# Two-layer adaptive-norm network: HGRN with short convolution, Mamba-style SSD, squared-ReLU MLPs

A Trainium2 kernel in Tile, and a series of changes to it. Each change is traced through the code, then its result is given.

The kernel keeps the activations `x` in SBUF as 8 planes of 1024 prompt tokens and 8 samples, and carries them through an even mixer, an MLP, an odd mixer and a second MLP. `need` loads one weight unit by DMA and splits it into `hi` and `lo` float32r parts, and `mm3` issues three matmuls per 128-deep product into one PSUM bank, which the scalar and vector engines empty. The 96 columns of `mod`, which hold shifts, scales and gates, are made in 24 chunks of four columns: four before the even mixer, eight between its parts and twelve after it. Working tiles come from tagged pools such as 16 `t2` slots, 4 `whi` and 4 `wlo` slots and 4 `h16` slots; a slot is taken at the first write and given up after the last access. The order between engines follows from the order in which the code reads and writes each tile.

## The inputs

The reference program's inputs, by name, type and shape:

~~~text
x_prompt: float32 [1, 1024, 1024]
x_sample: float32 [8, 1, 1024]
c_prompt: float32 [1, 1024]
c_sample: float32 [8, 1024]
state_hgrn: float32 [1, 8, 4, 128, 128]
state_shortconv: float32 [1, 8, 2, 512]
state_ssm: float32 [1, 8, 32, 64, 128]
state_mconv: float32 [1, 8, 3, 3072]
ada_w: float32 [2, 1024, 6144]
ada_b: float32 [2, 6144]
norm_mix: float32 [2, 1024]
norm_mlp: float32 [2, 1024]
norm_final: float32 [1024]
w_in_even: float32 [1, 1024, 3584]
hgrn_lb: float32 [2, 512]
hgrn_gnorm: float32 [1, 128]
sc_w: float32 [1, 3, 512]
w_out_even: float32 [1, 1024, 1024]
w_in_odd: float32 [1, 1024, 5152]
mconv_w: float32 [1, 4, 3072]
mconv_b: float32 [1, 3072]
dt_bias: float32 [1, 32]
a_log: float32 [1, 32]
d_skip: float32 [1, 32]
m_norm: float32 [1, 2048]
w_out_odd: float32 [1, 2048, 1024]
mlp_w1: float32 [2, 1024, 4096]
mlp_w2: float32 [2, 4096, 1024]
~~~

## The kernel

This version passes the check below.

~~~python
from contextlib import ExitStack
import concourse.bass as bass
import concourse.tile as tile
from concourse import mybir
from concourse._compat import with_exitstack
F32 = mybir.dt.float32
F32R = mybir.dt.float32r
I32 = mybir.dt.int32
AF = mybir.ActivationFunctionType
ALU = mybir.AluOpType
P = 128
D = 1024
KT = 8
T = 1024
NS = 8
TT = T + NS
EPS = 1e-6
NFF = 32
BLK = ((0, 512, 512), (512, 256, 256), (768, 264, 256))
HALF_BLKS = ((0,), (1, 2))
HALF_N = (512, 520)
W2 = 528
_V = {}
_n = 0
for _name, _w in (("adab", 96), ("nmix", 16), ("nmlp", 16), ("nfin", 8), ("lb", 8), ("gn", 1), ("scw", 12),
                  ("mcw", 96), ("mcb", 24), ("mnorm", 16), ("dtb", 1), ("alog", 1), ("dskip", 16)):
    _V[_name] = (_n, _w)
    _n += _w
NV = _n
CM = {"ident": (0, 128), "cmask": (128, 128), "dmask": (256, 128), "sel": (384, 16)}
NCM = 400
def unit_order():
    o = []
    head = lambda h: [("e", 8 + h), ("e", 4 + h), ("e", h), ("e", 12 + h)]
    o += head(0) + head(1) + head(2) + [("eo", 0), ("eo", 1)] + head(3)
    o += [("e", 20), ("e", 24), ("e", 21), ("e", 25), ("eo", 2), ("eo", 3), ("e", 16), ("e", 17)]
    o += [("e", 22), ("e", 26), ("e", 23), ("e", 27), ("eo", 4), ("eo", 5), ("e", 18), ("e", 19), ("eo", 6), ("eo", 7)]
    for l in range(2):
        if l == 1:
            for hf in range(2):
                o += odd_half_order()
        for c in range(NFF // 2):
            o += [(f"w1{l}", 2 * c), (f"w1{l}", 2 * c + 1), (f"w2{l}", 2 * c), (f"w2{l}", 2 * c + 1)]
    return o
def odd_half_order():
    bcx = lambda g: [("o", 32 + g), ("o", 36 + g)] + [("o", 16 + 4 * g + m) for m in range(4)]
    z = lambda g: [("o", 4 * g + m) for m in range(4)]
    out = lambda g: [("oo", 4 * g + m) for m in range(4)]
    o = [("dt", 0)] + bcx(0) + bcx(1) + z(0) + bcx(2) + out(0) + z(1) + bcx(3) + out(1) + z(2) + z(3) + out(2) + out(3)
    return o
@with_exitstack
def kernel_body(ctx: ExitStack, tc: tile.TileContext, A: dict):
    nc = tc.nc
    V, S, PE, G = nc.vector, nc.scalar, nc.tensor, nc.gpsimd
    cst = ctx.enter_context(tc.tile_pool(name="cst", bufs=1))
    big = ctx.enter_context(tc.tile_pool(name="big", bufs=1))
    wp = ctx.enter_context(tc.tile_pool(name="wp", bufs=1))
    tp = ctx.enter_context(tc.tile_pool(name="tp", bufs=1))
    ps = ctx.enter_context(tc.tile_pool(name="ps", bufs=1, space=bass.MemoryType.PSUM))
    dr = ctx.enter_context(tc.tile_pool(name="dr", bufs=1, space=bass.MemoryType.DRAM))
    def t2(w=W2, dtype=F32):
        t = tp.tile([P, W2], dtype, name="t2", tag="t2", bufs=16)
        return t[:, :w]
    def dtt_(w=136):
        t = tp.tile([P, 136], F32, name="dtr", tag="dtr", bufs=5)
        return t[:, :w]
    def sm(w):
        t = tp.tile([P, 64], F32, name="sm", tag="sm", bufs=6)
        return t[:, :w]
    def pg():
        return ps.tile([P, 512], F32, name="pg", tag="pg", bufs=4)
    def psm():
        return ps.tile([P, 512], F32, name="psm", tag="psm", bufs=4)
    def dma(out, in_):
        nc.sync.dma_start(out=out, in_=in_)
    cv = cst.tile([P, NV], F32, name="cv")
    cm = cst.tile([P, NCM], F32, name="cm")
    ct = cst.tile([P, KT, 32], F32, name="ct")
    dma(ct, A["cT"])
    dma(cv, A["cvec"])
    dma(cm, A["cmat"])
    def vec(name, i=0, w=1):
        o = _V[name][0]
        return cv[:, o + i:o + i + w]
    ident = cm[:, 0:128]
    cmask = cm[:, 128:256]
    dmask = cm[:, 256:384].bitcast(I32)
    sel = cm[:, 384:384 + 16]
    ones = cst.tile([P, P], F32, name="ones")
    V.memset(ones, 1.0)
    epst = cst.tile([P, 1], F32, name="epst")
    V.memset(epst, EPS)
    x = big.tile([P, KT, TT], F32, name="x")
    mod = cst.tile([P, 96, 9], F32, name="mod")
    S.activation(ct, ct, AF.Silu)
    ada_n = [0]
    def ada_chunk(idx):
        pt = psm()
        for r in range(4):
            for kk in range(2):
                k = 2 * r + kk
                j = k % 4
                raw = wp.tile([P, 512], F32, name="raw", tag="raw", bufs=4)
                dma(raw, A["ada"][idx * 4 + r][:, kk * 512:kk * 512 + 512])
                PE.matmul(pt[32 * j:32 * j + 32], ct[:, k], raw,
                          start=k < 4, stop=k >= 4, tile_position=(0, 32 * j))
        st = t2(512)
        S.copy(st, pt)
        pm = psm()
        pmv = pm[:, 0:64].rearrange("p (a b) -> p a b", b=16)
        for q in range(4):
            PE.matmul(pmv[:, q, :], st[:, q * P:q * P + P], sel, start=True, stop=True)
        i0 = idx * 4
        V.tensor_add(mod[:, i0:i0 + 4, :], pmv[:, :, 0:9], vec("adab", i0, 4).unsqueeze(2).broadcast_to([P, 4, 9]))
    def ada_more(n):
        for _ in range(n):
            if ada_n[0] < 24:
                ada_chunk(ada_n[0])
                ada_n[0] += 1
    def mi(l, comp):
        return l * 48 + comp * 8
    def make_amod(l, comp, nname):
        a = cst.tile([P, KT, 9], F32, name=f"am_{nname}{l}")
        i = mi(l, comp)
        V.tensor_scalar(a, mod[:, i:i + 8, :], -0.5, -0.5, op0=ALU.mult, op1=ALU.add)
        V.tensor_mul(a, a, vec(nname, l * 8, 8).unsqueeze(2).broadcast_to([P, 8, 9]))
        return a
    order = unit_order()
    wpos = [0]
    def need(kind, idx):
        i = wpos[0]
        assert order[i] == (kind, idx), (i, order[i], kind, idx)
        wpos[0] += 1
        hi = wp.tile([P, 1024], F32R, name="whi", tag="whi", bufs=4)
        lo = wp.tile([P, 1024], F32R, name="wlo", tag="wlo", bufs=4)
        for q in range(2):
            c = slice(512 * q, 512 * q + 512)
            raw = wp.tile([P, 512], F32, name="raw", tag="raw", bufs=4)
            dma(raw, A["W"][WIDX[(kind, idx)]][:, c])
            S.copy(hi[:, c], raw)
            V.tensor_sub(lo[:, c], raw, hi[:, c].bitcast(F32))
        return hi, lo
    WIDX = {}
    for u in order:
        if u not in WIDX:
            WIDX[u] = len(WIDX)
    def mm3(pt, trip):
        n = len(trip)
        for i, (wh, wl, xh, xl) in enumerate(trip):
            PE.matmul(pt, wh, xh, start=i == 0, stop=False)
            PE.matmul(pt, wh, xl, start=False, stop=False)
            PE.matmul(pt, wl, xh, start=False, stop=i == n - 1)
    def new_h(hf):
        n = HALF_N[hf]
        hh = big.tile([P, KT, n], F32R, name="hh", tag="h16", bufs=4, padded_shape=[P, KT, 520])
        hl = big.tile([P, KT, n], F32R, name="hl", tag="h16", bufs=4, padded_shape=[P, KT, 520])
        return hh, hl
    H = [None, None]
    def hsl(k, b):
        hf = 0 if b == 0 else 1
        s, n, _ = BLK[b]
        o = 0 if b < 2 else 256
        return H[hf][0][:, k, o:o + n], H[hf][1][:, k, o:o + n]
    def gemm_h(unit, b):
        s, n, _ = BLK[b]
        pt = pg()
        hi, lo = unit
        mm3(pt[:, :n], [(hi[:, k * P:k * P + P], lo[:, k * P:k * P + P]) + hsl(k, b) for k in range(KT)])
        return pt[:, :n]
    def newton(ss, n, cnt):
        l = t2(n)
        S.activation(l, ss, AF.Ln, bias=epst, scale=1.0 / cnt)
        S.activation(l, l, AF.Exp, scale=-0.5)
        v = t2(n)
        S.activation(v, ss, AF.Identity, bias=epst, scale=1.0 / cnt)
        q = t2(n)
        S.activation(q, l, AF.Square)
        V.tensor_mul(q, q, v)
        V.scalar_tensor_tensor(l, q, 3.0, l, op0=ALU.subtract, op1=ALU.mult)
        return l
    class Norm:
        def __init__(self, b):
            self.b, self.acc, self.prev = b, None, None
        def add(self, m):
            s, n, _ = BLK[self.b]
            if self.acc is None:
                self.acc = t2(n)
                S.activation(self.acc, x[:, m, s:s + n], AF.Square)
            else:
                q = t2(n)
                S.activation(q, x[:, m, s:s + n], AF.Square)
                V.tensor_add(self.acc, self.acc, q)
        def rstd(self):
            s, n, _ = BLK[self.b]
            pt = psm()
            PE.matmul(pt[:, :n], ones, self.acc, start=True, stop=True)
            return newton(pt[:, :n], n, D)
        def finish(self, am, shi):
            s, n, npr = BLK[self.b]
            r = self.rstd()
            hf = 0 if self.b == 0 else 1
            o = 0 if self.b < 2 else 256
            hh, hl = H[hf]
            for k in range(KT):
                q = t2(npr)
                V.scalar_tensor_tensor(q, x[:, k, s:s + npr], am[:, k, 0:1], r[:, :npr], op0=ALU.mult, op1=ALU.mult)
                hs = hh[:, k, o:o + npr]
                S.activation(hs, q, AF.Identity, bias=mod[:, shi + k, 0:1])
                V.scalar_tensor_tensor(hl[:, k, o:o + npr], q, mod[:, shi + k, 0:1], hs.bitcast(F32),
                                       op0=ALU.add, op1=ALU.subtract)
            if npr < n:
                q = sm(64).rearrange("p (k b) -> p k b", b=NS)
                V.tensor_mul(q, x[:, :, T:TT], r[:, npr:n].unsqueeze(1).broadcast_to([P, KT, NS]))
                V.tensor_mul(q, q, am[:, :, 1:9])
                V.tensor_add(q, q, mod[:, shi:shi + 8, 1:9])
                hs = hh[:, :, o + npr:o + n]
                S.copy(hs, q)
                V.tensor_sub(hl[:, :, o + npr:o + n], q, hs.bitcast(F32))
    class Resid:
        def __init__(self, gi):
            self.gi = gi
            self.acc = tp.tile([P, KT, NS], F32, name="racc", tag="racc", bufs=2)
            V.memset(self.acc, 0.0)
        def add(self, m, b, pt):
            s, n, npr = BLK[b]
            V.scalar_tensor_tensor(x[:, m, s:s + npr], pt[:, :npr], mod[:, self.gi + m, 0:1], x[:, m, s:s + npr],
                                   op0=ALU.mult, op1=ALU.add)
            if npr < n:
                V.tensor_add(self.acc[:, m, :], pt[:, npr:n], self.acc[:, m, :])
        def fin_sample(self, m):
            V.tensor_mul(self.acc[:, m, :], self.acc[:, m, :], mod[:, self.gi + m, 1:9])
            V.tensor_add(x[:, m, T:TT], x[:, m, T:TT], self.acc[:, m, :])
    def out_proj(units, srcs, res, blks, last=None):
        def one(m, b):
            n = BLK[b][1]
            pt = pg()
            mm3(pt[:, :n], [(u[0][:, m * P:m * P + P], u[1][:, m * P:m * P + P]) + s(b) for u, s in zip(units, srcs)])
            res.add(m, b, pt[:, :n])
        if last is None:
            for m in range(KT):
                for b in blks:
                    one(m, b)
        else:
            for b in blks:
                nm = Norm(b)
                for m in range(KT):
                    one(m, b)
                    if BLK[b][2] < BLK[b][1]:
                        res.fin_sample(m)
                    nm.add(m)
                last(nm)
    FW = 1040
    def new_ff():
        return (tp.tile([P, FW], F32R, name="ffh", tag="ffh", bufs=2), tp.tile([P, FW], F32R, name="ffl", tag="ffl", bufs=2))
    def ff_src(ff):
        return lambda b: (ff[0][:, BLK[b][0]:BLK[b][0] + BLK[b][1]], ff[1][:, BLK[b][0]:BLK[b][0] + BLK[b][1]])
    def split_to(hi, lo, src):
        S.copy(hi, src)
        V.tensor_sub(lo, src, hi.bitcast(F32))
    def mlp(l, res, last):
        def first(u, ff, b):
            s, n, _ = BLK[b]
            pt = gemm_h(u, b)
            r = t2(n)
            S.activation(r, pt, AF.Relu)
            V.scalar_tensor_tensor(r, pt, 0.0, r, op0=ALU.max, op1=ALU.mult)
            split_to(ff[0][:, s:s + n], ff[1][:, s:s + n], r)
        NCH = NFF // 2
        for c in range(NCH):
            us = [need(f"w1{l}", 2 * c), need(f"w1{l}", 2 * c + 1)]
            ffs = [new_ff(), new_ff()]
            if c == 0:
                for b in range(3):
                    for u, ff in zip(us, ffs):
                        first(u, ff, b)
            else:
                for u, ff in zip(us, ffs):
                    for b in range(3):
                        first(u, ff, b)
            u2 = [need(f"w2{l}", 2 * c), need(f"w2{l}", 2 * c + 1)]
            out_proj(u2, [ff_src(f) for f in ffs], res, (0, 1, 2), last if c == NCH - 1 else None)
    lbt = cst.tile([P, 4], F32, name="lbt")
    lbo = cst.tile([P, 4], F32, name="lbo")
    def hgrn_consts():
        e = sm(8)
        mx = sm(4)
        V.tensor_max(mx, vec("lb", 0, 4), vec("lb", 4, 4))
        V.tensor_sub(e[:, 0:4], vec("lb", 0, 4), mx)
        V.tensor_sub(e[:, 4:8], vec("lb", 4, 4), mx)
        S.activation(e, e, AF.Exp)
        V.tensor_add(mx, e[:, 0:4], e[:, 4:8])
        V.reciprocal(mx, mx)
        V.tensor_mul(lbt, e[:, 4:8], mx)
        V.tensor_scalar(lbo, lbt, -1.0, 1.0, op0=ALU.mult, op1=ALU.add)
    gnh = cst.tile([P, 1], F32, name="gnh")
    scs = cst.tile([P, 4, NS, 2], F32, name="scs")
    scp_o = cst.tile([P, 4, 2], F32, name="scp_o")
    scs_o = cst.tile([P, 4, NS, 2], F32, name="scs_o")
    def evac_copy(hf, unit, func=None, dst=None):
        t = t2(HALF_N[hf]) if dst is None else dst
        for b in HALF_BLKS[hf]:
            n = BLK[b][1]
            o = 0 if b < 2 else 256
            pt = gemm_h(unit, b)
            if func is None:
                S.copy(t[:, o:o + n], pt)
            else:
                S.activation(t[:, o:o + n], pt, func)
        return t
    def head_v(h, hf, st):
        vt = evac_copy(hf, st["u_v"])
        pt = psm()
        for sb in range(4):
            PE.transpose(pt[:, sb * P:sb * P + P], vt[:, sb * P:sb * P + P], ident)
        vn = t2(512)
        V.tensor_copy(vn, pt)
        st["vn", hf] = vn
        if hf == 1:
            vd = dr.tile([NS, P], F32, name="vd", tag="vd", bufs=2)
            dma(vd.rearrange("b p -> p b"), vt[:, 512:520])
            vb = [t2(512), t2(512)]
            for q in range(2):
                dma(vb[q], vd[4 * q:4 * q + 4].rearrange("(o b) p -> o (b p)", o=1).broadcast_to([P, 512]))
            st["vb"] = vb
    def head_f(h, hf, st):
        n = HALF_N[hf]
        f = evac_copy(hf, st["u_f"], AF.Sigmoid)
        V.tensor_scalar(f, f, lbo[:, h:h + 1], lbt[:, h:h + 1], op0=ALU.mult, op1=ALU.add)
        k = t2(n)
        V.tensor_scalar(k, f, -1.0, 1.0, op0=ALU.mult, op1=ALU.add)
        if hf == 1:
            fs = sm(16)
            V.tensor_copy(fs[:, 0:8], f[:, 512:520])
            V.tensor_copy(fs[:, 8:16], k[:, 512:520])
            st["fs"] = fs
        S.activation(f[:, :512], f[:, :512], AF.Ln)
        Bc = t2(512)
        for sb in range(4):
            c = slice(sb * P, sb * P + P)
            V.tensor_tensor_scan(Bc[:, c], ones, f[:, c], 0.0, op0=ALU.mult, op1=ALU.add)
        B4 = Bc.rearrange("p (a t) -> p a t", t=P)
        B8 = Bc.rearrange("p (a t) -> p a t", t=64)
        k4 = k[:, :512].rearrange("p (a t) -> p a t", t=P)
        dec = sm(4)
        S.activation(dec, B4[:, :, P - 1], AF.Exp)
        e = t2(512)
        e4 = e.rearrange("p (a t) -> p a t", t=P)
        V.tensor_sub(e4, B4[:, :, P - 1:P].broadcast_to([P, 4, P]), B4)
        S.activation(e, e, AF.Exp)
        V.tensor_mul(e, e, k[:, :512])
        pt = psm()
        for sb in range(4):
            PE.transpose(pt[:, sb * P:sb * P + P], e[:, sb * P:sb * P + P], ident)
        kn = t2(512)
        S.copy(kn, pt)
        dm = t2(512)
        V.tensor_sub(dm.rearrange("p (a t) -> p a t", t=64), B8, B8[:, :, 31:32].broadcast_to([P, 8, 64]))
        kd = t2(512)
        S.activation(kd, dm, AF.Exp, scale=-1.0)
        V.tensor_mul(kd, kd, k[:, :512])
        xx = t2(512)
        xx4 = xx.rearrange("p (a t) -> p a t", t=P)
        V.tensor_sub(xx4[:, :, 0:64], B4[:, :, 63:64].broadcast_to([P, 4, 64]), B4[:, :, 0:64])
        V.tensor_sub(xx4[:, :, 64:P], B4[:, :, 64:P], B4[:, :, 63:64].broadcast_to([P, 4, 64]))
        S.activation(xx, xx, AF.Exp)
        V.tensor_mul(xx4[:, :, 0:64], xx4[:, :, 0:64], k4[:, :, 0:64])
        st["f", hf] = (Bc, dec, kn, dm, kd, xx)
        pd = psm()
        for sb in range(4):
            PE.matmul(pd[:, sb * P:sb * P + P], kn[:, sb * P:sb * P + P], st["vn", hf][:, sb * P:sb * P + P],
                      start=True, stop=True)
        Ss = []
        Sh = t2(512)
        for sb in range(4):
            Ss.append(st.get("S"))
            Sn = Sh[:, sb * P:sb * P + P]
            if Ss[-1] is None:
                V.tensor_copy(Sn, pd[:, 0:P])
            else:
                V.scalar_tensor_tensor(Sn, Ss[-1], dec[:, sb:sb + 1], pd[:, sb * P:sb * P + P],
                                       op0=ALU.mult, op1=ALU.add)
            st["S"] = Sn
        st["Ss", hf] = Ss
        if hf == 1:
            dma(A["o_hgp"][h], st["S"])
    def head_q(h, hf, st):
        n = HALF_N[hf]
        q = evac_copy(hf, st["u_q"])
        Bc, dec, kn, dm, kd, xx = st["f", hf]
        q4 = q[:, :512].rearrange("p (a t) -> p a t", t=P)
        xx4 = xx.rearrange("p (a t) -> p a t", t=P)
        if hf == 1:
            qs = sm(8)
            V.tensor_copy(qs, q[:, 512:520])
            st["qs"] = qs
        S.activation(dm, dm, AF.Exp)
        V.tensor_mul(dm, dm, q[:, :512])
        V.tensor_mul(xx4[:, :, 64:P], xx4[:, :, 64:P], q4[:, :, 64:P])
        S.activation(Bc, Bc, AF.Exp)
        V.tensor_mul(Bc, Bc, q[:, :512])
        at = t2(512)
        at4 = at.rearrange("p (a t) -> p a t", t=P)
        G.memset(at, 0.0)
        pa = psm()
        pa4 = pa.rearrange("p (a t) -> p a t", t=P)
        for sb in range(4):
            c = slice(sb * P, sb * P + P)
            PE.matmul(pa[:, c], kd[:, c], dm[:, c], start=True, stop=True)
        V.copy_predicated(at4, dmask.unsqueeze(1).broadcast_to([P, 4, P]), pa4)
        px = psm()
        for sb in range(4):
            PE.matmul(px[0:64, sb * 64:sb * 64 + 64], xx4[:, sb, 0:64], xx4[:, sb, 64:P], start=True, stop=True)
        S.copy(at4[0:64, :, 64:P], px[0:64, 0:256].rearrange("p (a t) -> p a t", t=64))
        po = psm()
        for sb in range(4):
            c = slice(sb * P, sb * P + P)
            Sp = st["Ss", hf][sb]
            PE.matmul(po[:, c], st["vn", hf][:, c], at[:, c], start=True, stop=Sp is None)
            if Sp is not None:
                PE.matmul(po[:, c], Sp, Bc[:, c], start=False, stop=True)
        o = t2(n)
        S.copy(o[:, :512], po)
        if hf == 1:
            hgrn_sample(h, st, o)
        st["o", hf] = o
    def hgrn_sample(h, st, o):
        fs, qs, vb = st["fs"], st["qs"], st["vb"]
        po = psm()
        for q in range(2):
            stt = t2(512)
            dma(stt, A["st_hg"][h][:, q * 512:q * 512 + 512])
            for bb in range(4):
                b = 4 * q + bb
                c = slice(bb * P, bb * P + P)
                S.mul(stt[:, c], stt[:, c], fs[:, b:b + 1])
                V.scalar_tensor_tensor(stt[:, c], vb[q][:, c], fs[:, 8 + b:9 + b], stt[:, c], op0=ALU.mult, op1=ALU.add)
                PE.matmul(po[:, b:b + 1], stt[:, c], qs[:, b:b + 1], start=True, stop=True)
            dma(A["o_hgs"][h][:, q * 512:q * 512 + 512], stt)
        S.copy(o[:, 512:520], po[:, 0:8])
    def head_go(h, hf, st, ff):
        sg = evac_copy(hf, st["u_g"], AF.Silu)
        o = st["o", hf]
        t0 = 0 if hf == 0 else 512
        pieces = ((0, 512),) if hf == 0 else ((0, 256), (256, 264))
        for s, n in pieces:
            c = slice(s, s + n)
            q = t2(n)
            S.activation(q, o[:, c], AF.Square)
            pt = psm()
            PE.matmul(pt[:, :n], ones, q, start=True, stop=True)
            r = newton(pt[:, :n], n, P)
            V.tensor_mul(r, r, o[:, c])
            V.scalar_tensor_tensor(r, r, gnh, sg[:, c], op0=ALU.mult, op1=ALU.mult)
            split_to(ff[0][:, t0 + s:t0 + s + n], ff[1][:, t0 + s:t0 + s + n], r)
    def head(h, ff):
        st = {}
        st["u_v"] = need("e", 8 + h)
        for hf in range(2):
            head_v(h, hf, st)
        st["u_f"] = need("e", 4 + h)
        for hf in range(2):
            head_f(h, hf, st)
        st["u_q"] = need("e", h)
        for hf in range(2):
            head_q(h, hf, st)
        st["u_g"] = need("e", 12 + h)
        for hf in range(2):
            head_go(h, hf, st, ff)
    def conv_uv(j):
        u_c = need("e", 20 + j)
        cgs = [evac_copy(hf, u_c) for hf in range(2)]
        u_h = need("e", 24 + j)
        w = lambda tap: vec("scw", tap * 4 + j)
        prev = None
        outs = []
        for hf in range(2):
            n = HALF_N[hf]
            u = t2(n + 2)
            if hf == 0:
                V.memset(u[:, 0:2], 0.0)
            else:
                V.tensor_copy(u[:, 0:2], prev[:, 512:514])
            for b in HALF_BLKS[hf]:
                o = 0 if b < 2 else 256
                nb = BLK[b][1]
                pt = gemm_h(u_h, b)
                V.tensor_mul(u[:, 2 + o:2 + o + nb], pt, cgs[hf][:, o:o + nb])
            c = t2(n)
            S.mul(c[:, :512], u[:, 2:514], w(2))
            V.scalar_tensor_tensor(c[:, :512], u[:, 1:513], w(1), c[:, :512], op0=ALU.mult, op1=ALU.add)
            V.scalar_tensor_tensor(c[:, :512], u[:, 0:512], w(0), c[:, :512], op0=ALU.mult, op1=ALU.add)
            if hf == 1:
                us = u[:, 514:522]
                S.mul(c[:, 512:520], us, w(2))
                V.scalar_tensor_tensor(c[:, 512:520], scs[:, j, :, 1], w(1), c[:, 512:520], op0=ALU.mult, op1=ALU.add)
                V.scalar_tensor_tensor(c[:, 512:520], scs[:, j, :, 0], w(0), c[:, 512:520], op0=ALU.mult, op1=ALU.add)
                V.tensor_copy(scp_o[:, j, :], u[:, 512:514])
                V.tensor_copy(scs_o[:, j, :, 0], scs[:, j, :, 1])
                V.tensor_copy(scs_o[:, j, :, 1], us)
            prev = u
            outs.append(c)
        return outs
    def conv_gate_blk(unit, outs, ff, b):
        s, n, _ = BLK[b]
        hf = 0 if b == 0 else 1
        o = 0 if b < 2 else 256
        pt = gemm_h(unit, b)
        c = outs[hf][:, o:o + n]
        V.tensor_mul(c, pt, c)
        split_to(ff[0][:, s:s + n], ff[1][:, s:s + n], c)
    def even_mixer(res, last):
        hgrn_consts()
        V.tensor_scalar(gnh, vec("gn"), -0.5, None, op0=ALU.mult)
        dma(scs, A["st_sc"])
        fa = [new_ff(), new_ff()]
        head(0, fa[0])
        ada_more(2)
        head(1, fa[1])
        ada_more(2)
        fb = [new_ff(), new_ff()]
        head(2, fb[0])
        out_proj([need("eo", 0), need("eo", 1)], [ff_src(f) for f in fa], res, (0, 1, 2))
        ada_more(2)
        head(3, fb[1])
        ada_more(2)
        c0 = conv_uv(0)
        c1 = conv_uv(1)
        out_proj([need("eo", 2), need("eo", 3)], [ff_src(f) for f in fb], res, (0, 1, 2))
        fa = [new_ff(), new_ff()]
        for j, c in ((0, c0), (1, c1)):
            u = need("e", 16 + j)
            for b in range(3):
                conv_gate_blk(u, c, fa[j], b)
        c0 = conv_uv(2)
        c1 = conv_uv(3)
        out_proj([need("eo", 4), need("eo", 5)], [ff_src(f) for f in fa], res, (0, 1, 2))
        fa = [new_ff(), new_ff()]
        u0, u1 = need("e", 18), need("e", 19)
        for b in range(3):
            conv_gate_blk(u0, c0, fa[0], b)
            conv_gate_blk(u1, c1, fa[1], b)
        dma(A["o_scp"], scp_o)
        dma(A["o_scs"], scs_o)
        out_proj([need("eo", 6), need("eo", 7)], [ff_src(f) for f in fa], res, (0, 1, 2), last)
    halo = cst.tile([P, 24, 3], F32, name="halo")
    mst = cst.tile([P, 3, 24, NS], F32, name="mst")
    mxs = cst.tile([P, 24, NS], F32, name="mxs")
    na = cst.tile([P, 1], F32, name="na")
    class Odd:
        pass
    def odd_dt(hf, o):
        u = need("dt", 0)
        nt = 136 if hf else 128
        raw = dtt_(nt)
        hs3 = tp.tile([P, 6, P], F32, name="hs3", tag="hs3", bufs=1)
        for b in HALF_BLKS[hf]:
            pt = gemm_h(u, b)
            r0 = 0 if b < 2 else 2
            for rr in range(BLK[b][2] // P):
                r = r0 + rr
                S.activation(raw[32 * r:32 * r + 32, 0:P], pt[32 * r:32 * r + 32, rr * P:rr * P + P], AF.Identity,
                             bias=vec("dtb")[32 * r:32 * r + 32])
            if b == 2:
                S.activation(raw[:, P:nt], pt[:, 256:264], AF.Identity, bias=vec("dtb"))
        e, q, z = dtt_(nt), dtt_(nt), dtt_(nt)
        S.activation(e, raw, AF.Abs)
        S.activation(e, e, AF.Exp, scale=-1.0)
        V.tensor_scalar(q, e, 2.0, None, op0=ALU.add)
        V.reciprocal(q, q)
        V.tensor_mul(z, e, q)
        V.tensor_mul(e, z, z)
        V.tensor_scalar(q, e, 1.0 / 17.0, None, op0=ALU.mult)
        for c in (15, 13, 11, 9, 7, 5, 3):
            V.scalar_tensor_tensor(q, q, 1.0 / c, e, op0=ALU.add, op1=ALU.mult)
        V.scalar_tensor_tensor(q, q, 1.0, z, op0=ALU.add, op1=ALU.mult)
        V.tensor_scalar(q, q, 2.0, None, op0=ALU.mult)
        dtt = dtt_(nt)
        V.scalar_tensor_tensor(dtt, raw, 0.0, q, op0=ALU.max, op1=ALU.add)
        da = e
        V.tensor_scalar(da, dtt, na, None, op0=ALU.mult)
        cs = raw
        V.tensor_tensor_scan(cs[:, 0:P], ones, da[:, 0:P], 0.0, op0=ALU.mult, op1=ALU.add)
        csd = dr.tile([P, P], F32, name="csd", tag="csd", bufs=2)
        dma(csd, cs[:, 0:P])
        ecs = z[:, 0:P]
        S.activation(ecs, cs[:, 0:P], AF.Exp)
        esd = dr.tile([P, P], F32, name="esd", tag="esd", bufs=2)
        dma(esd, ecs)
        cdd = dr.tile([P, 1], F32, name="cdd", tag="cdd", bufs=2)
        dma(cdd, ecs[:, P - 1:P])
        o.cd = hs3[:, 3]
        dma(o.cd, cdd.rearrange("(o p) a -> o (p a)", o=1).broadcast_to([P, P]))
        dl = q[:, 0:P]
        S.activation(dl, cs[:, 0:P], AF.Exp, bias=cs[:, P - 1:P], scale=-1.0)
        pt = psm()
        PE.transpose(pt[:, 0:P], dtt[:, 0:P], ident)
        PE.transpose(pt[:, P:2 * P], cs[:, 0:P], ident)
        PE.transpose(pt[:, 2 * P:3 * P], dl, ident)
        o.nat = hs3[:, 0:3]
        V.tensor_copy(o.nat[:, 0], pt[:, 0:P])
        V.tensor_copy(o.nat[:, 1], pt[:, P:2 * P])
        V.tensor_copy(o.nat[:, 2], pt[:, 2 * P:3 * P])
        o.csd, o.esd = csd, esd
        if hf:
            sd = dr.tile([2, 32, NS], F32, name="sd")
            es = sm(8)
            S.activation(es, da[:, P:nt], AF.Exp)
            dma(sd[0], dtt[0:32, P:nt])
            dma(sd[1], es[0:32])
            o.dts = hs3[:, 4:6].rearrange("p q (m b) -> p q m b", b=NS)
            for q in range(2):
                sv = sd[q].rearrange("(m h) b -> h m b", h=2)
                for hh in range(2):
                    dma(o.dts[64 * hh:64 * hh + 64, q], sv[hh:hh + 1].broadcast_to([64, 16, NS]))
    def odd_conv(hf, t, unit, dst):
        n = HALF_N[hf]
        raw = t2(n + 3)
        acc = t2(n)
        w = lambda tap: vec("mcw", tap * 24 + t)
        bias = vec("mcb", t)
        if hf == 0:
            G.memset(raw[:, 0:3], 0.0)
        else:
            V.tensor_copy(raw[:, 0:3], halo[:, t, :])
        for b in HALF_BLKS[hf]:
            o = 0 if b < 2 else 256
            nb = BLK[b][1]
            pt = gemm_h(unit, b)
            S.copy(raw[:, 3 + o:3 + o + nb], pt)
            S.activation(acc[:, o:o + nb], pt, AF.Identity, bias=bias, scale=w(3))
        for tap in (2, 1, 0):
            V.scalar_tensor_tensor(acc[:, :512], raw[:, tap:tap + 512], w(tap), acc[:, :512], op0=ALU.mult, op1=ALU.add)
            if hf:
                V.scalar_tensor_tensor(acc[:, 512:520], mst[:, tap, t, :], w(tap), acc[:, 512:520],
                                       op0=ALU.mult, op1=ALU.add)
        V.tensor_copy(halo[:, t, :], raw[:, 512:515])
        if hf:
            V.tensor_copy(mxs[:, t, :], raw[:, 515:523])
        S.activation(dst, acc, AF.Silu)
    def odd_bcx(hf, g, o):
        par = 4 * (g % 2)
        Bt, Ct = o.bcz[:, par, 0:HALF_N[hf]], o.bcz[:, par + 1, 0:HALF_N[hf]]
        odd_conv(hf, 16 + g, need("o", 32 + g), Bt)
        yield
        odd_conv(hf, 20 + g, need("o", 36 + g), Ct)
        yield
        for m in range(4):
            odd_conv(hf, 4 * g + m, need("o", 16 + 4 * g + m), o.xy[:, par + m, 0:HALF_N[hf]])
            yield
    def odd_ssd(hf, g, o):
        par = 4 * (g % 2)
        Bt, Ct = o.bcz[:, par], o.bcz[:, par + 1]
        xt = [o.xy[:, par + m] for m in range(4)]
        pb = psm()
        for r in range(4):
            PE.transpose(pb[:, r * P:r * P + P], Bt[:, r * P:r * P + P], ident)
        Bn = t2(512)
        S.copy(Bn, pb)
        pc = psm()
        for r in range(4):
            c = slice(r * P, r * P + P)
            PE.matmul(pc[:, c], Bt[:, c], Ct[:, c], start=True, stop=True)
        cb = t2(512)
        V.tensor_mul(cb.rearrange("p (a t) -> p a t", t=P), pc.rearrange("p (a t) -> p a t", t=P),
                     cmask.unsqueeze(1).broadcast_to([P, 4, P]))
        yield
        for r in range(4):
            c = slice(r * P, r * P + P)
            hs = 32 * r + 8 * g
            first = hf == 0 and r == 0
            Ws = []
            for q in range(2):
                R = t2(512)
                dma(R, o.csd[hs + 4 * q:hs + 4 * q + 4].rearrange("(o h) t -> o (h t)", o=1).broadcast_to([P, 512]))
                for hh in range(4):
                    S.activation(R[:, hh * P:hh * P + P], R[:, hh * P:hh * P + P], AF.Relu,
                                 bias=o.nat[:, 1, hs + 4 * q + hh:hs + 4 * q + hh + 1], scale=-1.0)
                S.activation(R, R, AF.Exp, scale=-1.0)
                R4 = R.rearrange("p (a t) -> p a t", t=P)
                V.tensor_mul(R4, R4, cb[:, c].unsqueeze(1).broadcast_to([P, 4, P]))
                Ws.append(R)
            px = psm()
            for m in range(4):
                PE.transpose(px[:, m * P:m * P + P], xt[m][:, c], ident)
            xd = t2(512)
            nat8 = lambda i: o.nat[:, i, hs:hs + 8].unsqueeze(2).broadcast_to([P, 8, 64])
            v8 = lambda a: a.rearrange("p (a t) -> p a t", t=64)
            V.tensor_mul(v8(xd), v8(px), nat8(0))
            xw = t2(512)
            V.tensor_mul(v8(xw), v8(xd), nat8(2))
            yd = psm()
            for m in range(4):
                for hh in range(2):
                    h8 = 2 * m + hh
                    PE.matmul(yd[64 * hh:64 * hh + 64, m * P:m * P + P], xd[:, h8 * 64:h8 * 64 + 64],
                              Ws[h8 // 4][:, (h8 % 4) * P:(h8 % 4) * P + P], start=True, stop=True)
            St = o.S[g]
            if not first:
                yo = psm()
                for m in range(4):
                    PE.matmul(yo[:, m * P:m * P + P], St[:, m * P:m * P + P], Ct[:, c], start=True, stop=True)
                E = t2(512)
                for hh in range(2):
                    ev = o.esd[hs:hs + 8].rearrange("(m h) t -> h m t", h=2)[hh:hh + 1]
                    dma(E[64 * hh:64 * hh + 64].rearrange("p (m t) -> p m t", t=P), ev.broadcast_to([64, 4, P]))
                V.tensor_mul(E, yo, E)
                V.tensor_add(E, yd, E)
                ysrc = E
            else:
                ysrc = yd
            dS = psm()
            PE.matmul(dS, Bn[:, c], xw, start=True, stop=True)
            if first:
                V.tensor_copy(St, dS)
            else:
                V.tensor_mul(v8(St), v8(St), o.cd[:, hs:hs + 8].unsqueeze(2).broadcast_to([P, 8, 64]))
                V.tensor_add(St, dS, St)
            for m in range(4):
                V.scalar_tensor_tensor(xt[m][:, c], xt[m][:, c], vec("dskip", 4 * g + m), ysrc[:, m * P:m * P + P],
                                       op0=ALU.mult, op1=ALU.add)
            yield
        if hf:
            dma(A["o_ssp"][g], o.S[g])
    def odd_sample(g, o):
        par = 4 * (g % 2)
        bc = []
        for i in range(2):
            d = dr.tile([NS, P], F32, name="bcd", tag="bcd", bufs=4)
            dma(d.rearrange("b p -> p b"), o.bcz[:, par + i, 512:520])
            for q in range(2):
                t = t2(512)
                dma(t, d[4 * q:4 * q + 4].rearrange("(o b) p -> o (b p)", o=1).broadcast_to([P, 512]))
                bc.append(t)
        yield
        for m in range(4):
            mm = 4 * g + m
            xs = o.xy[:, par + m, 512:520]
            dx = sm(16)
            V.tensor_mul(dx[:, 0:8], o.dts[:, 0, mm, :], xs)
            for q in range(2):
                stt = t2(512)
                dma(stt, A["st_ss"][mm][:, q * 512:q * 512 + 512])
                jk = t2(P)
                for bb in range(4):
                    b = 4 * q + bb
                    c = slice(bb * P, bb * P + P)
                    S.mul(stt[:, c], stt[:, c], o.dts[:, 1, mm, b:b + 1])
                    V.scalar_tensor_tensor(stt[:, c], bc[q][:, c], dx[:, b:b + 1], stt[:, c], op0=ALU.mult, op1=ALU.add)
                    V.scalar_tensor_tensor(jk, stt[:, c], 1.0, bc[2 + q][:, c], op0=ALU.mult, op1=ALU.mult,
                                           accum_out=dx[:, 8 + b:9 + b])
                dma(A["o_sss"][mm][:, q * 512:q * 512 + 512], stt)
            V.scalar_tensor_tensor(xs, xs, vec("dskip", mm), dx[:, 8:16], op0=ALU.mult, op1=ALU.add)
            yield
    def odd_z(hf, g, o):
        par = 4 * (g % 2)
        n = HALF_N[hf]
        for m in range(4):
            z = o.bcz[:, (2, 3, 6, 7)[m], 0:n]
            evac_copy(hf, need("o", 4 * g + m), AF.Silu, dst=z)
            y = o.xy[:, par + m, 0:n]
            V.tensor_mul(y, y, z)
            yield
    def odd_norm(hf, g, o):
        par = 4 * (g % 2)
        n = HALF_N[hf]
        acc = t2(n)
        S.activation(acc, o.xy[:, par, 0:n], AF.Square)
        for m in range(1, 4):
            q = t2(n)
            S.activation(q, o.xy[:, par + m, 0:n], AF.Square)
            V.tensor_add(acc, acc, q)
        fh = [new_ff(), new_ff()]
        srcs = []
        rs = []
        for b in HALF_BLKS[hf]:
            nb = BLK[b][1]
            oo = 0 if b < 2 else 256
            pt = psm()
            PE.matmul(pt[:, :nb], ones, acc[:, oo:oo + nb], start=True, stop=True)
            rs.append((oo, nb, newton(pt[:, :nb], nb, 512)))
        for m in range(4):
            f = fh[m // 2]
            f0 = 520 * (m % 2)
            for oo, nb, r in rs:
                y = o.xy[:, par + m, oo:oo + nb]
                V.scalar_tensor_tensor(y, y, o.mn[:, 4 * g + m:4 * g + m + 1], r, op0=ALU.mult, op1=ALU.mult)
                split_to(f[0][:, f0 + oo:f0 + oo + nb], f[1][:, f0 + oo:f0 + oo + nb], y)
            def src(b, f=f, f0=f0):
                oo = 0 if b < 2 else 256
                nb = BLK[b][1]
                return f[0][:, f0 + oo:f0 + oo + nb], f[1][:, f0 + oo:f0 + oo + nb]
            srcs.append(src)
        return srcs
    def odd_mixer(res, norm_half, last):
        o = Odd()
        dma(mst, A["st_mc"])
        S.activation(na, vec("alog"), AF.Exp)
        V.tensor_scalar(na, na, -1.0, None, op0=ALU.mult)
        o.mn = cst.tile([P, 16], F32, name="mn")
        V.tensor_scalar(o.mn, vec("mnorm", 0, 16), -0.5, None, op0=ALU.mult)
        o.S = [t2(512) for _ in range(4)]
        o.xy = big.tile([P, 8, 520], F32, name="xy", tag="h16", bufs=4)
        o.bcz = big.tile([P, 8, 520], F32, name="bcz", tag="h16", bufs=4)
        def run(*gens):
            gens = [g for g in gens if g is not None]
            while gens:
                for g in list(gens):
                    try:
                        next(g)
                    except StopIteration:
                        gens.remove(g)
        def outp(hf, g, srcs, lst=None):
            for pr in range(2):
                us = [need("oo", 4 * g + 2 * pr), need("oo", 4 * g + 2 * pr + 1)]
                out_proj(us, srcs[2 * pr:2 * pr + 2], res, HALF_BLKS[hf], lst if pr == 1 else None)
        for hf in range(2):
            smp = (lambda g: odd_sample(g, o)) if hf else (lambda g: None)
            odd_dt(hf, o)
            run(odd_bcx(hf, 0, o))
            run(odd_bcx(hf, 1, o), odd_ssd(hf, 0, o), smp(0))
            run(odd_z(hf, 0, o))
            s0 = odd_norm(hf, 0, o)
            run(odd_bcx(hf, 2, o), odd_ssd(hf, 1, o), smp(1))
            outp(hf, 0, s0)
            run(odd_z(hf, 1, o))
            s1 = odd_norm(hf, 1, o)
            run(odd_bcx(hf, 3, o), odd_ssd(hf, 2, o), smp(2))
            outp(hf, 1, s1)
            run(odd_z(hf, 2, o), odd_ssd(hf, 3, o), smp(3))
            s2 = odd_norm(hf, 2, o)
            run(odd_z(hf, 3, o))
            outp(hf, 2, s2)
            if hf == 0:
                norm_half()
            s3 = odd_norm(hf, 3, o)
            outp(hf, 3, s3, last if hf else None)
        dma(A["o_mcp"], halo)
        dma(A["o_mcs"][:, 0:2], mst[:, 1:3])
        dma(A["o_mcs"][:, 2], mxs)
    xs = A["xT"]
    for b in range(2):
        c = slice(0, 512) if b == 0 else slice(512, TT)
        for q in range(2):
            dma(x[:, 4 * q:4 * q + 4, c], xs[:, 4 * q:4 * q + 4, c])
    ada_more(4)
    am = make_amod(0, 1, "nmix")
    H[0], H[1] = new_h(0), new_h(1)
    for b in range(3):
        nm = Norm(b)
        for m in range(KT):
            nm.add(m)
        nm.finish(am, mi(0, 0))
    state = {}
    def to_mlp(l):
        def last(nm):
            if nm.b == 0:
                state["am"] = make_amod(l, 4, "nmlp")
                H[0] = new_h(0)
                H[1] = new_h(1)
            nm.finish(state["am"], mi(l, 3))
        return last
    even_mixer(Resid(mi(0, 2)), to_mlp(0))
    ada_more(24)
    def to_odd(nm):
        if nm.b == 0:
            state["am1"] = make_amod(1, 1, "nmix")
            H[0] = new_h(0)
            nm.finish(state["am1"], mi(1, 0))
    mlp(0, Resid(mi(0, 5)), to_odd)
    def odd_second_half():
        H[1] = new_h(1)
        for b in (1, 2):
            nm = Norm(b)
            for m in range(KT):
                nm.add(m)
            nm.finish(state["am1"], mi(1, 0))
    def to_mlp1(nm):
        if nm.b == 1:
            state["am"] = make_amod(1, 4, "nmlp")
            H[0] = new_h(0)
            H[1] = new_h(1)
            n0 = Norm(0)
            for m in range(KT):
                n0.add(m)
            n0.finish(state["am"], mi(1, 3))
        nm.finish(state["am"], mi(1, 3))
    odd_mixer(Resid(mi(1, 2)), odd_second_half, to_mlp1)
    nf = cst.tile([P, KT], F32, name="nf")
    V.tensor_scalar(nf, vec("nfin", 0, 8), -0.5, None, op0=ALU.mult)
    def to_out(nm):
        s, n, _ = BLK[nm.b]
        r = nm.rstd()
        for m in range(KT):
            q = t2(n)
            V.scalar_tensor_tensor(q, x[:, m, s:s + n], nf[:, m:m + 1], r, op0=ALU.mult, op1=ALU.mult)
            dma(A["o_y"][m][:, s:s + n], q)
    mlp(1, Resid(mi(1, 5)), to_out)
_OUTS = {"o_y": (KT, P, TT), "o_hgp": (4, P, P), "o_hgs": (4, P, NS * P), "o_scp": (P, 4, 2), "o_scs": (P, 4, NS, 2),
         "o_ssp": (4, P, 512), "o_sss": (16, P, NS * P), "o_mcp": (P, 24, 3), "o_mcs": (P, 3, 24, NS)}
def pack(inputs):
    import numpy as np
    I = {k: np.asarray(v) for k, v in inputs.items()}
    f = np.ascontiguousarray
    out = {}
    xt = np.concatenate([I["x_prompt"][0], I["x_sample"][:, 0]], axis=0).T
    out["xT"] = f(xt.reshape(KT, P, TT).transpose(1, 0, 2))
    ct = np.zeros((D, 32), np.float32)
    ct[:, 0:1] = I["c_prompt"].T
    ct[:, 1:9] = I["c_sample"].T
    out["cT"] = f(ct.reshape(KT, P, 32).transpose(1, 0, 2))
    aw = I["ada_w"]
    out["ada"] = f(aw.reshape(2, 4, 2, P, 12, 512).transpose(0, 4, 1, 3, 2, 5).reshape(96, P, 1024))
    ch = lambda a: a.reshape(-1, P).T
    cols = {"adab": ch(I["ada_b"]), "nmix": ch(I["norm_mix"]), "nmlp": ch(I["norm_mlp"]), "nfin": ch(I["norm_final"]),
            "lb": ch(I["hgrn_lb"]), "gn": ch(I["hgrn_gnorm"]), "scw": ch(I["sc_w"]), "mcw": ch(I["mconv_w"]),
            "mcb": ch(I["mconv_b"]), "mnorm": ch(I["m_norm"]), "dtb": np.tile(I["dt_bias"][0], 4)[:, None],
            "alog": np.tile(I["a_log"][0], 4)[:, None],
            "dskip": np.repeat(I["d_skip"][0].reshape(16, 2).T, 64, axis=0)}
    cv = np.empty((P, NV), np.float32)
    for name, (o, w) in _V.items():
        cv[:, o:o + w] = cols[name]
    out["cvec"] = cv
    cm = np.zeros((P, NCM), np.float32)
    j, i = np.arange(P)[:, None], np.arange(P)[None, :]
    cm[:, 0:128] = j == i
    cm[:, 128:256] = i >= j
    cm[:, 256:384] = (i >= j) & (i // 64 == j // 64)
    cm[:, 384:400] = (np.arange(P)[:, None] % 32) == np.arange(16)[None, :]
    out["cmat"] = cm
    we, wo = I["w_in_even"][0], I["w_in_odd"][0]
    dtw = np.tile(wo[:, 5120:5152], (1, 4))
    col = lambda w, m: w[:, m * P:m * P + P].reshape(KT, P, P).transpose(1, 0, 2).reshape(P, 1024)
    row = lambda w, m: w[m * P:m * P + P]
    get = {"e": lambda i: col(we, i), "eo": lambda i: row(I["w_out_even"][0], i), "o": lambda i: col(wo, i),
           "oo": lambda i: row(I["w_out_odd"][0], i), "dt": lambda i: col(dtw, 0),
           "w10": lambda i: col(I["mlp_w1"][0], i), "w11": lambda i: col(I["mlp_w1"][1], i),
           "w20": lambda i: row(I["mlp_w2"][0], i), "w21": lambda i: row(I["mlp_w2"][1], i)}
    seen = list(dict.fromkeys(unit_order()))
    W = np.empty((len(seen), P, 1024), np.float32)
    for n, (kind, idx) in enumerate(seen):
        W[n] = get[kind](idx)
    out["W"] = W
    out["st_hg"] = f(I["state_hgrn"][0].transpose(1, 2, 0, 3).reshape(4, P, NS * P))
    out["st_sc"] = f(I["state_shortconv"][0].reshape(NS, 2, 4, P).transpose(3, 2, 0, 1))
    out["st_ss"] = f(I["state_ssm"][0].reshape(NS, 16, P, P).transpose(1, 2, 0, 3).reshape(16, P, NS * P))
    out["st_mc"] = f(I["state_mconv"][0].reshape(NS, 3, 24, P).transpose(3, 1, 2, 0))
    return out
def unpack(r):
    import numpy as np
    f = np.ascontiguousarray
    y = r["o_y"].reshape(D, TT).T
    hgs = r["o_hgs"].reshape(4, P, NS, P).transpose(2, 0, 1, 3)
    scp = r["o_scp"].transpose(2, 1, 0).reshape(2, 512)
    scs = r["o_scs"].transpose(2, 3, 1, 0).reshape(NS, 2, 512)
    ssp = r["o_ssp"].reshape(4, P, 8, 64).transpose(0, 2, 3, 1).reshape(32, 64, P)
    sss = r["o_sss"].reshape(16, P, NS, P).transpose(2, 0, 1, 3).reshape(NS, 32, 64, P)
    mcp = r["o_mcp"].transpose(2, 1, 0).reshape(3, 3072)
    mcs = r["o_mcs"].transpose(3, 1, 2, 0).reshape(NS, 3, 3072)
    return (f(y[None, :T]), f(y[T:, None]), f(r["o_hgp"][None, None]), f(hgs[None]), f(scp[None, None]), f(scs[None]),
            f(ssp[None, None]), f(sss[None]), f(mcp[None, None]), f(mcs[None]))
def kernel(**inputs):
    import concourse.bacc as _bacc
    import concourse.tile as _tile
    from concourse import mybir as _mybir
    from concourse.bass_utils import run_bass_kernel_spmd as _run
    arrays = pack(inputs)
    nc = _bacc.Bacc("TRN2", target_bir_lowering=False, num_devices=1)
    aps = {}
    for name, a in arrays.items():
        aps[name] = nc.dram_tensor(name, a.shape, _mybir.dt.from_np(a.dtype), kind="ExternalInput").ap()
    for name, shape in _OUTS.items():
        aps[name] = nc.dram_tensor(name, shape, _mybir.dt.float32, kind="ExternalOutput").ap()
    with _tile.TileContext(nc) as tc:
        kernel_body(tc, aps)
    r = _run(nc, [arrays], core_ids=[0])
    return unpack(r.results[0])
~~~

## The check

Each version is built for the chip and then run in the instruction-level simulator with its race detector on. The run must end, and the outputs must be finite and agree with the reference within bounds. A version can fail by a data race (a PSUM bank conflict among them), a semaphore race, a deadlock, NaN or inf, wrong values, a read of memory that it has not written, or a refusal by the build. The simulator fills memory that was never written with NaN and refuses most reads of bytes that still belong to an earlier tile. Tile gives a tile its slot at its first write; tiles of one tag take their slots in the order in which the code first writes them, while other ready work may be reordered; a deadlock over slots is found when the kernel is built.

## Change 1, to the kernel above

~~~diff
--- before.py
+++ after.py
@@ -93,30 +93,30 @@
     x = big.tile([P, KT, TT], F32, name="x")
     mod = cst.tile([P, 96, 9], F32, name="mod")
     S.activation(ct, ct, AF.Silu)
-    ada_n = [0]
-    def ada_chunk(idx):
-        pt = psm()
-        for r in range(4):
-            for kk in range(2):
-                k = 2 * r + kk
+    def ada_gen():
+        for idx in range(24):
+            pt = psm()
+            for k in range(KT):
                 j = k % 4
-                raw = wp.tile([P, 512], F32, name="raw", tag="raw", bufs=4)
-                dma(raw, A["ada"][idx * 4 + r][:, kk * 512:kk * 512 + 512])
-                PE.matmul(pt[32 * j:32 * j + 32], ct[:, k], raw,
-                          start=k < 4, stop=k >= 4, tile_position=(0, 32 * j))
-        st = t2(512)
-        S.copy(st, pt)
-        pm = psm()
-        pmv = pm[:, 0:64].rearrange("p (a b) -> p a b", b=16)
-        for q in range(4):
-            PE.matmul(pmv[:, q, :], st[:, q * P:q * P + P], sel, start=True, stop=True)
-        i0 = idx * 4
-        V.tensor_add(mod[:, i0:i0 + 4, :], pmv[:, :, 0:9], vec("adab", i0, 4).unsqueeze(2).broadcast_to([P, 4, 9]))
-    def ada_more(n):
+                raw = t2(512)
+                dma(raw, A["ada"][idx][:, k * 512:k * 512 + 512])
+                PE.matmul(pt[32 * j:32 * j + 32], ct[:, k], raw, start=k < 4, stop=k >= 4, tile_position=(0, 32 * j))
+                if k % 4 == 3:
+                    yield
+            st = t2(512)
+            S.copy(st, pt)
+            pm = psm()
+            pmv = pm[:, 0:64].rearrange("p (a b) -> p a b", b=16)
+            for q in range(4):
+                PE.matmul(pmv[:, q, :], st[:, q * P:q * P + P], sel, start=True, stop=True)
+            i0 = idx * 4
+            V.tensor_add(mod[:, i0:i0 + 4, :], pmv[:, :, 0:9],
+                         vec("adab", i0, 4).unsqueeze(2).broadcast_to([P, 4, 9]))
+            yield
+    ada_it = ada_gen()
+    def ada_steps(n):
         for _ in range(n):
-            if ada_n[0] < 24:
-                ada_chunk(ada_n[0])
-                ada_n[0] += 1
+            next(ada_it, None)
     def mi(l, comp):
         return l * 48 + comp * 8
     def make_amod(l, comp, nname):
@@ -129,6 +129,7 @@
     wpos = [0]
     def need(kind, idx):
         i = wpos[0]
+        ada_steps(1)
         assert order[i] == (kind, idx), (i, order[i], kind, idx)
         wpos[0] += 1
         hi = wp.tile([P, 1024], F32R, name="whi", tag="whi", bufs=4)
@@ -237,9 +238,11 @@
             mm3(pt[:, :n], [(u[0][:, m * P:m * P + P], u[1][:, m * P:m * P + P]) + s(b) for u, s in zip(units, srcs)])
             res.add(m, b, pt[:, :n])
         if last is None:
-            for m in range(KT):
-                for b in blks:
-                    one(m, b)
+            seq = [(m, b) for m in range(KT) for b in blks]
+            if len(blks) == 3:
+                seq[:6] = [(0, 0), (0, 1), (1, 0), (1, 1), (0, 2), (1, 2)]
+            for m, b in seq:
+                one(m, b)
         else:
             for b in blks:
                 nm = Norm(b)
@@ -514,15 +517,11 @@
         dma(scs, A["st_sc"])
         fa = [new_ff(), new_ff()]
         head(0, fa[0])
-        ada_more(2)
         head(1, fa[1])
-        ada_more(2)
         fb = [new_ff(), new_ff()]
         head(2, fb[0])
         out_proj([need("eo", 0), need("eo", 1)], [ff_src(f) for f in fa], res, (0, 1, 2))
-        ada_more(2)
         head(3, fb[1])
-        ada_more(2)
         c0 = conv_uv(0)
         c1 = conv_uv(1)
         out_proj([need("eo", 2), need("eo", 3)], [ff_src(f) for f in fb], res, (0, 1, 2))
@@ -654,13 +653,13 @@
         pb = psm()
         for r in range(4):
             PE.transpose(pb[:, r * P:r * P + P], Bt[:, r * P:r * P + P], ident)
-        Bn = t2(512)
+        Bn = o.bcz[:, 6, 0:512]
         S.copy(Bn, pb)
         pc = psm()
         for r in range(4):
             c = slice(r * P, r * P + P)
             PE.matmul(pc[:, c], Bt[:, c], Ct[:, c], start=True, stop=True)
-        cb = t2(512)
+        cb = o.bcz[:, 7, 0:512]
         V.tensor_mul(cb.rearrange("p (a t) -> p a t", t=P), pc.rearrange("p (a t) -> p a t", t=P),
                      cmask.unsqueeze(1).broadcast_to([P, 4, P]))
         yield
@@ -755,7 +754,7 @@
         par = 4 * (g % 2)
         n = HALF_N[hf]
         for m in range(4):
-            z = o.bcz[:, (2, 3, 6, 7)[m], 0:n]
+            z = o.bcz[:, 2 + m % 2, 0:n]
             evac_copy(hf, need("o", 4 * g + m), AF.Silu, dst=z)
             y = o.xy[:, par + m, 0:n]
             V.tensor_mul(y, y, z)
@@ -798,7 +797,9 @@
         V.tensor_scalar(na, na, -1.0, None, op0=ALU.mult)
         o.mn = cst.tile([P, 16], F32, name="mn")
         V.tensor_scalar(o.mn, vec("mnorm", 0, 16), -0.5, None, op0=ALU.mult)
-        o.S = [t2(512) for _ in range(4)]
+        sh = wp.tile([P, 2, 512], F32, name="s_h", tag="whi", bufs=4)
+        sl = wp.tile([P, 2, 512], F32, name="s_l", tag="wlo", bufs=4)
+        o.S = [sh[:, 0], sh[:, 1], sl[:, 0], sl[:, 1]]
         o.xy = big.tile([P, 8, 520], F32, name="xy", tag="h16", bufs=4)
         o.bcz = big.tile([P, 8, 520], F32, name="bcz", tag="h16", bufs=4)
         def run(*gens):
@@ -837,18 +838,17 @@
         dma(A["o_mcp"], halo)
         dma(A["o_mcs"][:, 0:2], mst[:, 1:3])
         dma(A["o_mcs"][:, 2], mxs)
-    xs = A["xT"]
-    for b in range(2):
-        c = slice(0, 512) if b == 0 else slice(512, TT)
+    norms = [Norm(b) for b in range(3)]
+    for b in range(3):
+        c = slice(BLK[b][0], BLK[b][0] + BLK[b][1])
         for q in range(2):
-            dma(x[:, 4 * q:4 * q + 4, c], xs[:, 4 * q:4 * q + 4, c])
-    ada_more(4)
+            dma(x[:, 4 * q:4 * q + 4, c], A["xT"][:, 4 * q:4 * q + 4, c])
+        for m in range(KT):
+            norms[b].add(m)
+        ada_steps(12 if b == 0 else 0)
     am = make_amod(0, 1, "nmix")
     H[0], H[1] = new_h(0), new_h(1)
-    for b in range(3):
-        nm = Norm(b)
-        for m in range(KT):
-            nm.add(m)
+    for nm in norms:
         nm.finish(am, mi(0, 0))
     state = {}
     def to_mlp(l):
@@ -860,7 +860,6 @@
             nm.finish(state["am"], mi(l, 3))
         return last
     even_mixer(Resid(mi(0, 2)), to_mlp(0))
-    ada_more(24)
     def to_odd(nm):
         if nm.b == 0:
             state["am1"] = make_amod(1, 1, "nmix")
@@ -909,7 +908,7 @@
     ct[:, 1:9] = I["c_sample"].T
     out["cT"] = f(ct.reshape(KT, P, 32).transpose(1, 0, 2))
     aw = I["ada_w"]
-    out["ada"] = f(aw.reshape(2, 4, 2, P, 12, 512).transpose(0, 4, 1, 3, 2, 5).reshape(96, P, 1024))
+    out["ada"] = f(aw.reshape(2, KT, P, 12, 512).transpose(0, 3, 2, 1, 4).reshape(24, P, KT * 512))
     ch = lambda a: a.reshape(-1, P).T
     cols = {"adab": ch(I["ada_b"]), "nmix": ch(I["norm_mix"]), "nmlp": ch(I["norm_mlp"]), "nfin": ch(I["norm_final"]),
             "lb": ch(I["hgrn_lb"]), "gn": ch(I["hgrn_gnorm"]), "scw": ch(I["sc_w"]), "mcw": ch(I["mconv_w"]),
~~~

The change turns the ada work into a generator stepped from `need`, stages its weights in `t2` tiles, reorders some `out_proj` steps, and moves `Bn`, `cb` and `o.S` into `bcz`, `whi` and `wlo` storage. Two things are to be checked: whether `ada_gen` has written every `mod` column before `Resid` or `make_amod` reads it, and whether `need` always gets `whi` and `wlo` slots while `o.S` is live.

`ada_gen` yields three times per chunk, the third time after the `V.tensor_add` that writes four `mod` columns. `ada_steps(12 if b == 0 else 0)` completes four chunks, columns 0 to 15, before `make_amod(0, 1, "nmix")`. Each `need` adds one step. The first `out_proj` follows 14 calls: 26 steps, columns 0 to 31, and `Resid(mi(0, 2))` reads 16 to 23. The last even `out_proj` follows 36 calls: 48 steps, columns 0 to 63, and `to_mlp(0)` reads 24 to 39. `Resid(mi(0, 5))` reads 40 to 47 in `mlp(0)`, also written. Step 72 falls at the 24th of the 64 calls in `mlp(0)`, so `to_odd` finds every column written.

`s_h` and `s_l` each hold one of four slots until the `o_ssp` copies of groups 1 and 3, which leaves three per tag. `odd_dt`, `odd_conv` and `odd_z` use up one unit before the next `need`, and `outp` holds two, so a slot always comes free from earlier matmuls. No `t2` tile of `ada_gen` lives across a yield; the fullest `need`, the one for `u_q`, finds 14 of 16 `t2` slots held, and each `raw` comes free after its one matmul. The `pt` held across yields takes one of four `psm` slots.

In `bcz`, B and C use planes 0, 1, 4 and 5, z uses 2 and 3, `Bn` 6 and `cb` 7, so no writer meets another's live plane.

Verdict: it passes the check.

Result: the version passed the check.

## Change 2, on top of change 1

~~~diff
--- before.py
+++ after.py
@@ -68,9 +68,9 @@
         t = tp.tile([P, 64], F32, name="sm", tag="sm", bufs=6)
         return t[:, :w]
     def pg():
-        return ps.tile([P, 512], F32, name="pg", tag="pg", bufs=4)
+        return ps.tile([P, 512], F32, name="pg", tag="ps", bufs=8)
     def psm():
-        return ps.tile([P, 512], F32, name="psm", tag="psm", bufs=4)
+        return ps.tile([P, 512], F32, name="psm", tag="ps", bufs=8)
     def dma(out, in_):
         nc.sync.dma_start(out=out, in_=in_)
     cv = cst.tile([P, NV], F32, name="cv")
~~~

The change puts the tiles of `pg` and `psm` under one PSUM tag, `ps`, with eight buffers in place of two tags of four. Two things are to be checked: whether every tile waiting for a `ps` slot depends only on releases that can happen before its first write, and whether the `pt` that `ada_gen` holds across yields keeps its bank and partial sums until `S.copy(st, pt)`.

Each `pg` or `psm` tile is `[P, 512]` fp32, 2 KiB per partition, one bank; eight slots are the eight banks. First writes come in code order. A `gemm_h` result is read before the next PSUM tile is written, and so are `pa`, `px` and `po` in `head_q`. In `odd_ssd`, `yd` stays open beside `yo`, or beside `dS` in the first chunk, which makes two. In the even layer and the first MLP, `pt` of `ada_gen` adds one to a single open tile. So at most two of eight slots wait on later code, and every other release depends on reads that come earlier.

`pt` is written at `k` 0 to 3, again at `k` 4 to 7 after a yield, and read by `S.copy(st, pt)` after another. That copy is its last access, so tiles first written between the yields take the other seven banks. The Trainium skill (PSUM — Partial Sum Buffer) says that a starting matmul clears written-bits only in its own bank and in the quadrants it writes. Quadrant `j` is started by `k` = `j` alone, so `k` = `j + 4` adds to its sum.

Verdict: it passes the check.

Result: the version passed the check.

## Change 3, to the kernel above

~~~diff
--- before.py
+++ after.py
@@ -520,9 +520,7 @@
         fb = [new_ff(), new_ff()]
         head(2, fb[0])
         out_proj([need("eo", 0), need("eo", 1)], [ff_src(f) for f in fa], res, (0, 1, 2))
-        ada_more(2)
         head(3, fb[1])
-        ada_more(2)
         c0 = conv_uv(0)
         c1 = conv_uv(1)
         out_proj([need("eo", 2), need("eo", 3)], [ff_src(f) for f in fb], res, (0, 1, 2))
@@ -654,7 +652,7 @@
         pb = psm()
         for r in range(4):
             PE.transpose(pb[:, r * P:r * P + P], Bt[:, r * P:r * P + P], ident)
-        Bn = t2(512)
+        Bn = o.bcz[:, 6, 0:512]
         S.copy(Bn, pb)
         pc = psm()
         for r in range(4):
~~~

The change removes the two later `ada_more(2)` calls from `even_mixer` and places `Bn` of `odd_ssd` in plane 6 of `o.bcz`. Two things are to be checked: whether all `mod` columns that `to_mlp(0)` reads inside `even_mixer` are written by then, and whether `bcz[:, 6]` holds `Bn` until its last `dS` matmul while `odd_z` or `odd_bcx` runs beside `odd_ssd`.

`ada_more(4)` and the two remaining `ada_more(2)` calls, after `head(0, fa[0])` and `head(1, fa[1])`, run chunks 0 to 7. A chunk writes `mod[:, i0:i0 + 4, :]` with `i0 = idx * 4`, so columns 0 to 31 are written. The last `out_proj` of `even_mixer` calls `last(nm)` of `to_mlp(0)`, which at `nm.b == 0` runs `make_amod(l, 4, "nmlp")`. `mi(0, 4)` is 32, so its `V.tensor_scalar` reads `mod[:, 32:40, :]`, the work of chunks 8 and 9. Those run in `ada_more(24)`, which the code reaches only after `even_mixer` returns; the write is ordered behind the read. The read meets unwritten memory.

`odd_bcx` writes planes 0, 1, 4 and 5, clear of `Bn`. `odd_z` writes `(2, 3, 6, 7)[m]`, and `run(odd_z(hf, 2, o), odd_ssd(hf, 3, o), smp(3))` alternates the generators: `m` 2 overwrites plane 6 after `r` 0, and `dS` for `r` 1 to 3 multiplies by z. This is a second fault. The first is met first, because the read stops the run, while wrong values show only when finished outputs are compared.

Verdict: it reads memory that it has not written, or goes out of bounds.

Result: the version read memory that it had not written, or went out of bounds.

~~~text
RuntimeError: Attempt to read data for sbuf tensor mod_83 (id: 12) accessed memory that's uninitialized
~~~

## Change 4, to the kernel above

This one passes the check and is taken as given; later changes start from it.

~~~diff
--- before.py
+++ after.py
@@ -292,6 +292,7 @@
         V.reciprocal(mx, mx)
         V.tensor_mul(lbt, e[:, 4:8], mx)
         V.tensor_scalar(lbo, lbt, -1.0, 1.0, op0=ALU.mult, op1=ALU.add)
+    hS = [None]
     gnh = cst.tile([P, 1], F32, name="gnh")
     scs = cst.tile([P, 4, NS, 2], F32, name="scs")
     scp_o = cst.tile([P, 4, 2], F32, name="scp_o")
@@ -453,7 +454,7 @@
             V.scalar_tensor_tensor(r, r, gnh, sg[:, c], op0=ALU.mult, op1=ALU.mult)
             split_to(ff[0][:, t0 + s:t0 + s + n], ff[1][:, t0 + s:t0 + s + n], r)
     def head(h, ff):
-        st = {}
+        st = {"n": 0}
         st["u_v"] = need("e", 8 + h)
         for hf in range(2):
             head_v(h, hf, st)
@@ -510,6 +511,7 @@
         split_to(ff[0][:, s:s + n], ff[1][:, s:s + n], c)
     def even_mixer(res, last):
         hgrn_consts()
+        hS[0] = tp.tile([P, 6, P], F32, name="hS", tag="hs3", bufs=1)
         V.tensor_scalar(gnh, vec("gn"), -0.5, None, op0=ALU.mult)
         dma(scs, A["st_sc"])
         fa = [new_ff(), new_ff()]
~~~

## Change 5, on top of change 4

~~~diff
--- before.py
+++ after.py
@@ -371,10 +371,10 @@
             PE.matmul(pd[:, sb * P:sb * P + P], kn[:, sb * P:sb * P + P], st["vn", hf][:, sb * P:sb * P + P],
                       start=True, stop=True)
         Ss = []
-        Sh = t2(512)
         for sb in range(4):
             Ss.append(st.get("S"))
-            Sn = Sh[:, sb * P:sb * P + P]
+            Sn = hS[0][:, st["n"] % 6]
+            st["n"] += 1
             if Ss[-1] is None:
                 V.tensor_copy(Sn, pd[:, 0:P])
             else:
~~~

The change stores the running states of `head_f` in the six planes of `hS`, chosen by `st["n"] % 6`, instead of a `t2` tile per half. Two things are to be checked: whether each state in `Ss` keeps its plane until `head_q` of its half has read it, and whether `hS` gives up the single `hs3` buffer before `odd_dt` first writes its own tile.

`st["n"]` starts at 0 in each head, and `head_f` stores one state per `sb`, four per half. The first half writes planes 0, 1, 2 and 3; the second half writes 4, 5, 0 and 1. `head` runs `head_f` for both halves before `head_q` for either. In the first half, `Ss` is none, plane 0, plane 1, plane 2. When `head_q(h, 0, st)` issues `PE.matmul(po[:, c], Sp, Bc[:, c], start=False, stop=True)`, planes 0 and 1 already hold the seventh and eighth states instead of the first and second. Code order puts these reads behind the overwrites, so for `sb` 1 and 2, tokens 128 to 383, the output adds a later state. The second half reads planes 3, 4, 5 and 0, which are right, and the state sent to `o_hgp` is the eighth, also right.

`hS` is last accessed by `head(3, fb[1])`: its matmuls and the `o_hgp` copy. All of these come before `odd_dt` in the code, so the one `hs3` buffer comes free without a circle.

The run therefore ends, but prompt tokens carry wrong mixer values into `o_y`.

Verdict: it gives wrong values.

Result: the version gave wrong values.

~~~text
output 0 (1, 1024, 1024): relative error 7.445e-02 (under 2e-2 is asked for); farthest at (0, 256, 822): 20.5596923828125 for -19.14763641357422
output 1 (8, 1, 1024): relative error 1.887e-06 (under 2e-2 is asked for); farthest at (3, 0, 818): 10.047833442687988 for 10.04794692993164
output 2 (1, 1, 4, 128, 128): relative error 2.401e-06 (under 2e-2 is asked for); farthest at (0, 0, 3, 83, 38): -0.4555855691432953 for -0.4555969536304474
output 3 (1, 8, 4, 128, 128): relative error 5.965e-07 (under 2e-2 is asked for); farthest at (0, 2, 0, 7, 117): 1.0455996990203857 for 1.045594334602356
output 4 (1, 1, 2, 512): relative error 7.772e-07 (under 2e-2 is asked for); farthest at (0, 0, 1, 9): -4.151773452758789 for -4.151778221130371
[cut]
~~~
